# A change to a kernel

A Trainium2 kernel in raw Bass. Each change is traced through the code before it is run; then its result is given, and at the end why.

## The inputs

From the reference program:

~~~python
D_MODEL = 2048
BATCH = 1
SEQ = 256
DEPTH = 1
D_FF = 5632
A_HEADS = 8
A_HEAD_DIM = 128
Q_LORA = 512
KV_LORA = 256
IDX_HEADS = 16
IDX_DIM = 128
TOPK_MAX = 256
Q_BLOCK = 128
B_HEADS = 8
B_HEAD_DIM = 128
CONV_WIDTH = 4
CHUNK = 64
B_WIDTH = B_HEADS * B_HEAD_DIM
D_MIX = A_HEADS * A_HEAD_DIM + B_WIDTH
IN_SPLITS = (Q_LORA, KV_LORA, IDX_DIM, IDX_HEADS, B_WIDTH, B_WIDTH, B_WIDTH, B_WIDTH, B_HEADS, B_HEADS)
D_IN = sum(IN_SPLITS)
DEEPNORM_ALPHA = (2.0 * DEPTH) ** 0.25
DEEPNORM_BETA = (8.0 * DEPTH) ** -0.25
EPS = 1e-6
kernel_name = 'hybrid_dsa_gdn_macaron_block'
~~~

The reference program's inputs, by name, type and shape:

~~~text
x: float32 [1, 256, 2048]
ffn1_w_gate: float32 [1, 2048, 5632]
ffn1_w_up: float32 [1, 2048, 5632]
ffn1_w_down: float32 [1, 5632, 2048]
ln1_g: float32 [1, 2048]
ln1_b: float32 [1, 2048]
w_in: float32 [1, 2048, 5024]
q_norm_g: float32 [1, 512]
kv_norm_g: float32 [1, 256]
w_uq: float32 [1, 512, 8, 128]
w_uk: float32 [1, 8, 128, 256]
w_uv: float32 [1, 8, 256, 128]
w_q_idx: float32 [1, 512, 2048]
k_idx_ln_g: float32 [1, 128]
k_idx_ln_b: float32 [1, 128]
conv_w: float32 [1, 4, 3072]
a_log: float32 [1, 8]
dt_bias: float32 [1, 8]
o_norm_g: float32 [1, 128]
w_out: float32 [1, 2048, 2048]
ln2_g: float32 [1, 2048]
ln2_b: float32 [1, 2048]
ffn2_w_gate: float32 [1, 2048, 5632]
ffn2_w_up: float32 [1, 2048, 5632]
ffn2_w_down: float32 [1, 5632, 2048]
ln3_g: float32 [1, 2048]
ln3_b: float32 [1, 2048]
~~~

## The kernel

This version passes the check below. Parts that the changes do not touch are left out, as marked.

~~~python
from contextlib import ExitStack
import concourse.bass as bass
from concourse import mybir
ALU = mybir.AluOpType
ACT = mybir.ActivationFunctionType
F32 = mybir.dt.float32
F32R = mybir.dt.float32r
I32 = mybir.dt.int32
AX_X = mybir.AxisListType.X
P = 128
BANK = 512
EPS = 1e-6
ALPHA = 2.0 ** 0.25
UNIT_KT = 2
# ... lines 15 to 24 stand in the diff
def ring_place(u, units, slots):
    if slots != SPLIT_SLOTS:
        return u % slots
    back = {0: 0, 1: 2, 2: 1}[units % slots]
    middle = max(1, units // 2)
    steps_back = min(max(u - middle, 0), back)
    return (u - 2 * steps_back) % slots
class Stream:
    def __init__(self, phases):
        self.phases = phases
# ... lines 35 to 37 left out
        for ph in phases:
            self.base.append(at)
            self.loads.append(list(loads))
            at += ph.iters * ph.units
# ... lines 42 to 44 left out
    def uses(ph, s):
        return sum(ring_place(u, ph.units, RAW_SLOTS) == s for u in range(ph.units))
    def index(self, p, it, u):
        return it * self.phases[p].units + (self.base[p] + u)
    def loaded(self, p, it, u):
        n = self.phases[p].units
        if u >= n:
            it, u = it + 1, u - n
# ... lines 53 to 55 left out
    def freed(self, p, it, u, slots):
        n = self.phases[p].units
        over = u >= n
        if over:
            it, u = it + 1, u - n
# ... lines 61 to 76 left out
def hybrid_block(nc, x, ffn1_w_gate, ffn1_w_up, ffn1_w_down, ln1_g, ln1_b, w_in, q_norm_g, kv_norm_g,
                 w_uq, w_uk, w_uv, w_q_idx, k_idx_ln_g, k_idx_ln_b, conv_w, a_log, dt_bias, o_norm_g,
                 w_out, ln2_g, ln2_b, ffn2_w_gate, ffn2_w_up, ffn2_w_down, ln3_g, ln3_b, out):
    T = x.shape[1] // P
    D = x.shape[2]
    KT = D // P
    FF = ffn1_w_gate.shape[2]
    FT = FF // P
    QR = q_norm_g.shape[1]
    KR = kv_norm_g.shape[1]
    AH, AD = w_uq.shape[2], w_uq.shape[3]
    ID = k_idx_ln_g.shape[1]
    IH = w_q_idx.shape[2] // ID
# ... lines 90 to 93 left out
    S = T * P
    RT = KR // P
    QT = QR // P
    A_COLS = QR + KR + ID + IH
# ... lines 98 to 103 left out
    OUT_CHUNKS = D // BANK
    KU = KT // UNIT_KT
    DOWN_U = FT // UNIT_KT
# ... lines 107 to 109 left out
    F1GU, F1D, WA, WZ, WB, WC, WQI, WUQ, WO, F2GU, F2D = range(11)
    QI_CHUNKS, UQ_CHUNKS, QU = IH * ID // BANK, AH * AD // BANK, QT // UNIT_KT
    st = Stream([
        Phase("ffn1 gate and up", GATE_CHUNKS, 2 * KU, BANK),
        Phase("ffn1 down", OUT_CHUNKS, DOWN_U, BANK),
        Phase("w_in: latents and index key", A_ITERS, KU, A_W),
        Phase("w_in: end of z, a, b", 1, KU, C_W),
        Phase("w_in: q k v", B_ITERS, KU, BANK),
        Phase("w_in: z", C_ITERS, KU, C_W),
        Phase("w_q_idx", 1, QI_CHUNKS * QU, BANK),
        Phase("w_uq", 1, UQ_CHUNKS * QU, BANK),
        Phase("w_out", OUT_CHUNKS, KU, BANK),
        Phase("ffn2 gate and up", GATE_CHUNKS, 2 * KU, BANK),
        Phase("ffn2 down", OUT_CHUNKS, DOWN_U, BANK),
    ])
    n0 = {F1GU: 0, F1D: 11, WA: 15, WZ: 17, WB: 18, WC: 24, WQI: 27, WUQ: 31, WO: 33, F2GU: 37, F2D: 48}
    n1 = {F1GU: 0, F2GU: 11}
    with ExitStack() as ctx:
# ... lines 128 to 131 left out
        def mz(name, kb, shape, dt=F32):
            return at(name, MZ + int(kb * KB), shape, dt)
        raw = at("raw", base, [P, RAW_SLOTS, UNIT_KT, BANK])
        whi = at("whi", base + 32 * KB, [P, SPLIT_SLOTS, UNIT_KT, BANK], F32R)
        wlo = at("wlo", base + 44 * KB, [P, SPLIT_SLOTS, UNIT_KT, BANK], F32R)
# ... lines 137 to 150 stand in the diff
        not_ahead = mz("not_ahead", 47, [P, P])
        pair_mask = mz("pair_mask", 47.5, [P, 6, P])
        pair_quarter = mz("pair_quarter", 63.5, [P, 6, P // 2])
        ident_quarter = mz("ident_quarter", 65, [P, P // 2])
# ... lines 155 to 164 left out
        sqs = mz("sqs", 32.5, [P, 2, BANK])
# ... lines 166 to 226 left out
        acc0 = psum("acc0", [P, 2, BANK])
        acc1 = psum("acc1", [P, 2, BANK])
        tp = psum("tp", [P, 4, BANK])
# ... lines 230 to 238 left out
        hi_done, lo_done, unit_used = sem("hi_done"), sem("lo_done"), sem("unit_used")
# ... lines 240 to 245 left out
        def load_unit(sp, p, it, u, src):
            s = ring_place(u, st.phases[p].units, RAW_SLOTS)
            free = st.freed(p, it, u, RAW_SLOTS)
            if free is not None:
                wait(sp, lo_done, free)
            sp.dma_start(raw[:, s, :, 0:src.shape[2]], src).then_inc(raw_loaded[s], 16)
        def cut_width(p, u):
            return st.phases[p].width if u < st.phases[p].units else BANK
        def split_place(p, it, u):
            n = st.phases[p].units
# ... lines 256 to 271 stand in the diff
            n, w = st.phases[p].units, cut_width(p, u)
            hi, _, s, free = split_place(p, it, u)
            r = ring_place(u % n, n, RAW_SLOTS)
            act.wait_ge(raw_loaded[r], st.loaded(p, it, u))
            if free is not None:
                wait(act, unit_used, free)
            act.activation(hi[:, s, :, 0:w], raw[:, r, :, 0:w], ACT.Copy).then_inc(hi_done, 1)
        def split_lo(dve, p, it, u):
            n, w = st.phases[p].units, cut_width(p, u)
            hi, lo, s, _ = split_place(p, it, u)
            r = ring_place(u % n, n, RAW_SLOTS)
            dve.wait_ge(hi_done, st.index(p, it, u + 1))
            dve.tensor_tensor(lo[:, s, :, 0:w], raw[:, r, :, 0:w], hi[:, s, :, 0:w].bitcast(F32),
                              ALU.subtract).then_inc(lo_done, 1)
        def token_mm(pe, p, it, u, acc, half, stat, kt0, first, last):
            w_hi, w_lo, s, _ = split_place(p, it, u)
            width = st.phases[p].width
            o = acc[:, half, 0:width]
            for k in range(UNIT_KT):
                kt = kt0 + k
                hi = stat[:, kt, 0, half * P:half * P + P]
                lo = stat[:, kt, 1, half * P:half * P + P]
                pe.matmul(o, hi, w_hi[:, s, k, 0:width], start=first and k == 0, stop=False)
                pe.matmul(o, hi, w_lo[:, s, k, 0:width], start=False, stop=False)
                ins = pe.matmul(o, lo, w_hi[:, s, k, 0:width], start=False, stop=last and k == UNIT_KT - 1)
            return ins
        def unit_mm(pe, p, it, u, acc, free, n_chunk, moving, stat, kt0, first, last, a_done=None):
            n = st.phases[p].units
            s = ring_place(u, n, SPLIT_SLOTS)
            pe.wait_ge(lo_done, st.index(p, it, u + 1))
            for half in range(2):
                if first and n_chunk is not None:
                    wait(pe, free[half], n_chunk)
                if moving == "w":
                    ins = token_mm(pe, p, it, u, acc, half, stat, kt0, first, last)
                else:
                    for c in range(2):
                        cols = slice((2 * half + c) * P, (2 * half + c) * P + P)
                        o = acc[:, half, c * S:c * S + S]
                        for k in range(UNIT_KT):
                            hi, lo = stat[:, kt0 + k, 0, :], stat[:, kt0 + k, 1, :]
                            end = last and k == UNIT_KT - 1
                            pe.matmul(o, whi[:, s, k, cols], hi, start=first and k == 0 and c == 0,
                                      stop=False, skip_group_check=True)
                            pe.matmul(o, whi[:, s, k, cols], lo, start=False, stop=False,
                                      skip_group_check=True)
                            ins = pe.matmul(o, wlo[:, s, k, cols], hi, start=False, stop=end,
                                            skip_group_check=True)
# ... lines 320 to 332 stand in the diff
                    ins.then_inc(acc0a_done, 1)
        def halves(bank):
            return bank.rearrange("p (k s) -> p k s", k=2)
        def to_xT_first_pe(pe):
            for pair, landed in ((0, sem("x_first")), (1, sem("x_loaded0"))):
                pe.wait_ge(landed, 16)
                for t in range(T):
                    for k in range(2):
                        ins = pe.transpose(tp[:, pair, k * S + t * P:k * S + t * P + P],
                                           resid[:, t, (2 * pair + k) * P:(2 * pair + k + 1) * P], ident[:])
                ins.then_inc(sem("xT_ps"), 1)
        def to_xT_pe(pe, e, q):
# ... lines 345 to 349 left out
                pe.wait_ge(sem("xT_lo"), q - 1)
            for t in range(T):
                for k in range(4):
# ... lines 353 to 363 stand in the diff
            elif u in (1, 3, 5):
                to_xT_pe(pe, 0, (u + 1) // 2)
            if u == 0:
                pe.wait_ge(sem("xT_lo_first"), 1)
# ... lines 368 to 378 stand in the diff
            pe.wait_ge(sem("ln_out"), 2 * OUT_CHUNKS * (e - 1) + NORM_ORDER.index((q, t)) + 1)
            for k in range(4):
                ins = pe.transpose(quarter_bank(q, t)[:, k * P:k * P + P],
                                   resid[:, t, (4 * q + k) * P:(4 * q + k + 1) * P], ident[:])
            ins.then_inc(sem("xT_ps"), 1)
        def tile_to_xT_act(act, e, q, t):
            act.wait_ge(sem("xT_ps"), 5 + quarter_of(e, q, t))
            act.activation(xT[:, 4 * q:4 * q + 4, 0, t * P:t * P + P],
                           quarter_bank(q, t).rearrange("p (k s) -> p k s", k=4), ACT.Copy).then_inc(sem("xT_hi"), 1)
        def tile_to_xT_dve(dve, e, q, t):
            dve.wait_ge(sem("xT_hi"), 4 + quarter_of(e, q, t))
            dve.tensor_tensor(xT[:, 4 * q:4 * q + 4, 1, t * P:t * P + P],
                              quarter_bank(q, t).rearrange("p (k s) -> p k s", k=4),
                              xT[:, 4 * q:4 * q + 4, 0, t * P:t * P + P].bitcast(F32),
                              ALU.subtract).then_inc(sem("xT_lo"), 1)
        def entry_units(pe, e, p, n_chunk):
            def half_unit(u, half):
                q, n = u // 2, st.phases[p].units
                pe.wait_ge(lo_done, st.index(p, 0, u + 1))
                pe.wait_ge(sem("xT_lo"), 4 + quarter_of(e, q, half))
                if u == 0:
                    pe.wait_ge(acc0_free[half], n_chunk)
                ins = token_mm(pe, p, 0, u, acc0, half, xT, 2 * u, u == 0, u == KU - 1)
                if half == 1:
# ... lines 403 to 455 stand in the diff
        def to_xT_act(act, e, q):
            if q == 0:
                act.wait_ge(sem("xT_ps"), 1)
                act.activation(xT[:, 0:UNIT_KT, 0, :], halves(tp[:, 0]), ACT.Copy).then_inc(sem("xT_hi_first"), 1)
                split_first_hi(act)
                act.wait_ge(sem("xT_ps"), 2)
                act.activation(xT[:, UNIT_KT:4, 0, :], halves(tp[:, 1]), ACT.Copy).then_inc(sem("xT_hi"), 1)
                return
            act.wait_ge(sem("xT_ps"), q + 2)
            act.activation(xT[:, 4 * q:4 * q + 4, 0, :], tp_pair(q % 2), ACT.Copy).then_inc(sem("xT_hi"), 1)
# ... lines 466 to 469 left out
        def to_xT_dve(dve, e, q):
            if q == 0:
                dve.wait_ge(sem("xT_hi_first"), 1)
                dve.tensor_tensor(xT[:, 0:UNIT_KT, 1, :], halves(tp[:, 0]), xT[:, 0:UNIT_KT, 0, :].bitcast(F32),
# ... lines 474 to 476 left out
                dve.tensor_tensor(xT[:, UNIT_KT:4, 1, :], halves(tp[:, 1]), xT[:, UNIT_KT:4, 0, :].bitcast(F32),
# ... lines 478 to 480 left out
            dve.tensor_tensor(xT[:, 4 * q:4 * q + 4, 1, :], tp_pair(q % 2),
                              xT[:, 4 * q:4 * q + 4, 0, :].bitcast(F32), ALU.subtract).then_inc(sem("xT_lo"), 1)
        def entry_dve(dve, u):
            q = {2: 1, 4: 2, 6: 3}.get(u)
# ... lines 485 to 500 stand in the diff
                                     in1=ln_g[:, cols], op0=ALU.subtract, op1=ALU.mult).then_inc(sem("ln_mid"), 1)
# ... lines 502 to 523 stand in the diff
        def norm_pool(pool, e):
            for t in range(T):
                pool.wait_ge(sem("ln_var"), T * e + t + 1)
                pool.tensor_tensor(rstd[:, t:t + 1], rstd[:, t:t + 1], half_neg[:, t:t + 1], ALU.pow)\
                    .then_inc(sem("ln_rstd"), 1)
        GU, DN = [F1GU, F2GU], [F1D, F2D]
        EXITS, ENTRIES = (F1D, WO, F2D), (WA, F2GU)
        def load_first(sp, view):
            for k, landed in enumerate((sem("raw_first"), raw_loaded[0])):
                sp.dma_start(raw[:, 0, k, :], view[:, k, 0:BANK]).then_inc(landed, 16)
        def split_first_hi(act):
            for k, (landed, done) in enumerate(((sem("raw_first"), sem("first_split")), (raw_loaded[0], hi_done))):
                act.wait_ge(landed, 16)
                act.activation(whi[:, 0, k, :], raw[:, 0, k, :], ACT.Copy).then_inc(done, 1)
        def split_first_lo(dve):
            for k, (hi, done) in enumerate(((sem("first_split"), sem("first_split")), (hi_done, lo_done))):
                dve.wait_ge(hi, 1)
                dve.tensor_tensor(wlo[:, 0, k, :], raw[:, 0, k, :], whi[:, 0, k, :].bitcast(F32),
                                  ALU.subtract).then_inc(done, 1)
        def first_unit_mm(pe):
            for k in range(UNIT_KT):
                pe.wait_ge((sem("first_split"), lo_done)[k], 2 - k)
                for half in range(2):
                    hi = xT[:, k, 0, half * P:half * P + P]
                    lo = xT[:, k, 1, half * P:half * P + P]
# ... lines 549 to 552 left out
            ins.then_inc(unit_used, 1)
# ... lines 554 to 572 left out
        def hT_pe(pe, f, c):
            for half in range(2):
                pe.wait_ge(acc1_free[half], c + n1[GU[f]])
# ... lines 576 to 580 left out
        def hT_act(act, f, c):
            act.wait_ge(sem("hT_ps"), c + f * GATE_CHUNKS)
            act.activation(hT[:, bass.ds(4 * (c - 1), 4), 0, :], tp_pair(0), ACT.Copy).then_inc(sem("hT_hi"), 1)
# ... lines 584 to 588 left out
        def gate_times_up(dve, f, c):
            dve.wait_ge(unit_used, st.index(GU[f], c, 0))
# ... lines 591 to 593 left out
        def ffn_pe(pe, f):
            def gate_up(c, prev):
# ... lines 596 to 613 left out
                for u in range(KU):
                    unit_mm(pe, GU[f], c, KU + u, acc1, acc1_free, c + n1[GU[f]], "w", xT, 2 * u, u == 0,
# ... lines 616 to 619 left out
            def down(c, tail, units):
                for u in range(units):
                    if tail and u == 0:
                        pe.wait_ge(sem("hT_lo"), (f + 1) * GATE_CHUNKS - 1)
                    if tail and 4 * (GATE_CHUNKS - 1) == 2 * u:
                        pe.wait_ge(sem("hT_lo"), (f + 1) * GATE_CHUNKS)
                    unit_mm(pe, DN[f], c, u, acc0, acc0_free, c + n0[DN[f]], "w", hT, 2 * u, u == 0,
                            u == DOWN_U - 1, acc0a_done)
                    if tail and u == 3:
                        hT_pe(pe, f, GATE_CHUNKS)
# ... lines 630 to 637 stand in the diff
                    entry_splits_act(act, 2, GU[f])
                for u in range(LEAD if prev or f == 0 else KU, 2 * KU + LEAD):
                    split_hi(act, GU[f], c, u)
                    if not prev and f == 0:
# ... lines 642 to 648 left out
                    if u == KU + 1:
                        act.wait_ge(unit_used, st.index(GU[f], c, KU))
                        if prev or f > 0:
                            act.wait_ge(sem("hT_ps"), c + f * GATE_CHUNKS)
                        act.activation(gated[:], acc0[:], ACT.Tanh, scale=0.5).then_inc(sem("tanh_gate"), 1)
# ... lines 654 to 656 left out
            def down(c, tail, lead):
                for u in range(LEAD, DOWN_U + lead):
                    split_hi(act, DN[f], c, u)
                    if u == 6 and tail:
                        hT_act(act, f, GATE_CHUNKS)
# ... lines 662 to 668 stand in the diff
                dve.wait_ge(acc0a_done, c + (n0[p] + 1))
            else:
                dve.wait_ge(unit_used, st.index(p, c, in_phase))
            dve.scalar_tensor_tensor(out=resid[:, t, cols], in0=acc0[:, t], scalar=scale,
                                     in1=resid[:, t, cols], op0=ALU.mult, op1=ALU.add)\
               .then_inc(acc0_free[t], 1)
            dve.wait_ge(acc0_free[t], c + (n0[p] + 1))
            if isinstance(c, int):
                where = stats[:, t, c]
            else:
                where = stats[:, t, bass.ds(c, 1), :].rearrange("p a s -> p (a s)")
            dve.bn_stats(where, resid[:, t, cols]).then_inc(sem("stats"), 1)
        def into_resid(dve, p, c, scale, in_phase):
            for t in range(T):
                resid_tile(dve, p, c, scale, in_phase, t)
        def ffn_dve(dve, f, last):
            def gate_up(c, prev):
# ... lines 686 to 689 left out
                for u in range(LEAD if prev or f == 0 else KU, 2 * KU + LEAD):
                    split_lo(dve, GU[f], c, u)
# ... lines 692 to 695 left out
                    if u == KU + 1:
                        dve.wait_ge(sem("tanh_gate"), c + (f * GATE_CHUNKS + 1))
                        for t in range(T):
                            dve.scalar_tensor_tensor(out=gated[:, t], in0=gated[:, t], scalar=1.0, in1=acc0[:, t],
# ... lines 700 to 703 left out
            def down(c, tail, lead):
                if tail:
                    gate_times_up(dve, f, GATE_CHUNKS)
                for u in range(LEAD, DOWN_U + lead):
                    split_lo(dve, DN[f], c, u)
                    if u == 6 and tail:
                        hT_dve(dve, f, GATE_CHUNKS)
                if isinstance(c, int) and c == OUT_CHUNKS - 1:
                    exit_tiles(dve, 2 * f, DN[f], 0.25 / ALPHA)
                else:
                    into_resid(dve, DN[f], c, 0.25 / ALPHA, DOWN_U)
# ... lines 715 to 721 stand in the diff
        CAUSAL_FILL, TAKEN = -3e38, -3.3e38
        G8 = BH // 2
        GROUPS = [(t, hh) for t in range(T) for hh in range(2)]
        SQ_ORDER = [(i, t, hh) for i in (1, 0) for t, hh in GROUPS]
# ... lines 726 to 729 left out
        UPPER, LOWER = slice(0, HALF), slice(HALF, P)
        QUARTERS = (UPPER, LOWER)
        NAMES = ["xa", "ax", "spl", "sp", "beta", "tb", "g", "eg", "ekd", "gc", "rq", "rk",
                 "c1", "c2", "c3", "vbs", "qs", "qs2", "sso", "ro", "co", "lk"]
        assert len(NAMES) <= 24
        def sm(name):
            return small[:, NAMES.index(name)]
# ... lines 737 to 740 left out
        def heads4(bank):
            return bank.rearrange("p (h c) -> p h c", h=G8)
        def heads8(bank):
            return bank.rearrange("p (h c) -> p h c", h=BH)
# ... lines 745 to 769 left out
        def y_ups(lvl, t):
            done = T * (lvl - 1) + t + 1
            return done + (t + 1 if lvl == LEVELS else T if lvl > LEVELS else 0)
        def mixer_loads(sp):
            in_v = w_in[0].rearrange("(k p) n -> p k n", p=P)
            for p, iters, width, col0 in ((WA, A_ITERS, A_W, 0), (WZ, 1, C_W, A_COLS + 3 * BW + C_ITERS * C_W),
                                          (WB, B_ITERS, BANK, A_COLS), (WC, C_ITERS, C_W, A_COLS + 3 * BW)):
# ... lines 777 to 781 left out
            for p, view, chunks in ((WQI, qi_v, QI_CHUNKS), (WUQ, uq_v, UQ_CHUNKS)):
                for j in range(chunks):
                    for u in range(QU):
                        load_unit(sp, p, 0, j * QU + u, view[:, 2 * u:2 * u + 2, j * BANK:(j + 1) * BANK])
            out_v = w_out[0].rearrange("(k p) n -> p k n", p=P)
            with sp.Fori(0, OUT_CHUNKS) as c:
                for u in range(KU):
                    load_unit(sp, WO, c, u, out_v[:, 2 * u:2 * u + 2, bass.ds(c * BANK, BANK)])
        def mixer_pool(pool):
            pool.wait_ge(unit_used, st.index(WA, 0, 0))
            for dst, src, n in ((cq_g, q_norm_g, QR), (ckv_g, kv_norm_g, KR), (ki_g, k_idx_ln_g, ID),
                                (ki_b, k_idx_ln_b, ID)):
# ... lines 794 to 799 stand in the diff
            pool.tensor_scalar(rs[:, 0], ss[:, 0], 1.0 / QR, EPS, ALU.mult, ALU.add).then_inc(sem("lat_rs"), 1)
            pool.tensor_scalar(rs[:, 1], ss[:, 1], 1.0 / KR, EPS, ALU.mult, ALU.add).then_inc(sem("lat_rs"), 1)
            pool.tensor_scalar(rs[:, 2], kmv[:, :, 1], EPS, None, ALU.add).then_inc(sem("lat_rs"), 1)
# ... lines 803 to 849 left out
                pool.tensor_tensor(kb[:, n % 2], group(ktok, t, hh), sm_group("c1", t, hh), ALU.mult)\
# ... lines 851 to 860 left out
            for lvl in range(1, LEVELS + 1):
# ... lines 862 to 872 left out
                if lvl == 1:
                    pool.wait_ge(unit_used, st.index(WQI, 0, 0))
# ... lines 875 to 903 left out
            pool.wait_ge(unit_used, st.index(WO, 2, 0))
# ... lines 905 to 926 left out
        def mixer_act(act):
            def read_acc0(p, c, units, dst, col0=0):
                for t in range(T):
                    if t == 0:
                        act.wait_ge(acc0a_done, c + (n0[p] + 1))
                    else:
                        act.wait_ge(unit_used, st.index(p, c, units))
# ... lines 934 to 945 left out
            def latent_squares(t):
                act.wait_ge(acc0_free[t], n0[WZ])
# ... lines 948 to 960 left out
            def qkv_chunk(c, prev):
# ... lines 962 to 971 left out
                for half in range(2):
                    if half == 0:
                        act.wait_ge(acc0a_done, c + (n0[WB] + 1))
                    else:
                        act.wait_ge(unit_used, st.index(WB, c, KU))
                    act.activation(xs[:, 2 * half:2 * half + 2, TAPS - 1:], halves(acc0[:, half]), ACT.Copy)\
                       .then_inc(acc0_free[half], 1)
# ... lines 979 to 989 left out
            for c in range(C_ITERS):
                for u in range(LEAD, KU + LEAD):
# ... lines 992 to 996 left out
                    if i == 3:
                        act.activation(ckvT[:], halves(tp[:, 2]), ACT.Copy).then_inc(sem("latT"), 1)
                        act.activation(kidxT[:], tp[:, 3, 0:S], ACT.Copy).then_inc(sem("latT"), 1)
# ... lines 1000 to 1031 left out
            for w in range(LATENT_UNITS):
                p, u = latent_stage(w)
                split_hi(act, p, 0, u + LEAD)
                if u % QU == QU - 1:
                    j, dst = u // QU, (qidxT if p == WQI else qT)
                    for half in range(2):
                        if half == 0:
                            act.wait_ge(acc0a_done, n0[p] + j + 1)
                        else:
                            act.wait_ge(unit_used, st.index(p, 0, u + 1))
                        act.activation(dst[:, 4 * j + 2 * half:4 * j + 2 * half + 2, :], halves(acc0[:, half]),
                                       ACT.Copy).then_inc(acc0_free[half], 1)
# ... lines 1044 to 1055 left out
                if 1 <= w < 5:
                    t, cols = (w - 1) // 2, slice(BANK * ((w - 1) % 2), BANK * ((w - 1) % 2) + BANK)
                    act.wait_ge(acc0_free[t], n0[WQI])
                    wait(act, sem("z"), w - 2)
                    act.activation(thz[:, w % 2], zab[:, t, cols], ACT.Tanh, scale=0.5).then_inc(sem("thz"), 1)
# ... lines 1061 to 1077 left out
            def four(name, done, b, dst, acc, scale=1.0):
                act.wait_ge(sem(name + "_ps"), done)
# ... lines 1080 to 1091 left out
            act.activation(o_first[:], all_heads(acc0), ACT.Copy).then_inc(sem("o_out"), 1)
# ... lines 1093 to 1097 left out
            act.activation(o_state[:], all_heads(acc0), ACT.Copy).then_inc(sem("o_out"), 1)
# ... lines 1099 to 1106 left out
            def oT_hi(h):
                act.wait_ge(sem("oT_ps"), h + 1)
                act.activation(xT[:, h, 0, :], o_bank(h), ACT.Copy).then_inc(sem("oT_hi"), 1)
# ... lines 1110 to 1118 left out
            split_hi(act, WO, 0, 3)
            for q in range(2):
                act.wait_ge(sem("yT_ps"), q + 1)
                act.activation(xT[:, AH + 4 * q:AH + 4 * q + 4, 0, :], yT_banks(q), ACT.Copy)\
                   .then_inc(sem("y_hi"), 1)
            for u in range(4, KU + LEAD):
                split_hi(act, WO, 0, u)
# ... lines 1126 to 1132 stand in the diff
            act.wait_ge(sem("delta_gains"), 48)
            act.activation(sm("ax"), sm("ax"), ACT.Exp, scale=-1.0).then_inc(sem("gate_act"), 1)
            act.activation(alog[:], alog[:], ACT.Exp).then_inc(sem("gate_act"), 1)
            act.activation(sm("tb"), zab[:, :, BW + BH:BW + 2 * BH], ACT.Tanh, scale=0.5)\
               .then_inc(sem("gate_act"), 1)
        def pT_bank(i, key_tile):
            return (tp[:, 2 + key_tile], tp[:, key_tile])[i - 1]
        def mixer_dve(dve):
            entry_splits_dve(dve, 1, WA)
            for u in range(KU, KU + LEAD):
                split_lo(dve, WA, 0, u)
            with dve.Fori(1, A_ITERS) as c:
                for u in range(LEAD, KU + LEAD):
                    split_lo(dve, WA, c, u)
            key = slice(QR + KR, QR + KR + ID)
            def key_stats():
                for t in range(T):
                    dve.wait_ge(acc0_free[t], n0[WZ])
                for t in range(T):
                    dve.bn_stats(kstats[:, t], lat[:, t, key]).then_inc(sem("k_stats"), 1)
# ... lines 1153 to 1155 left out
                dve.tensor_scalar(widx[:], lat[:, :, QR + KR + ID:A_COLS], W_SCALE, None, ALU.mult)\
# ... lines 1157 to 1176 left out
            def conv(c, half, steps):
                dve.wait_ge(acc0_free[half], c + (n0[WB] + 1))
                for step in steps:
                    tap = TAPS - 1 - step
                    for j in (2 * half, 2 * half + 1):
# ... lines 1182 to 1186 left out
                        else:
                            dve.wait_ge(sem("conv_sum"), c * 16 + 8 * half + 2 * (step - 1) + j % 2 + 1)
# ... lines 1189 to 1242 left out
            def factors():
                dve.wait_ge(sem("qk_r"), 2)
                dve.wait_ge(sem("beta"), 1)
                dve.tensor_tensor(sm("c1"), sm("rk"), sm("beta"), ALU.mult).then_inc(sem("factors"), 1)
# ... lines 1247 to 1250 left out
                dve.tensor_tensor(sm("c2"), sm("c1"), sm("eg"), ALU.mult).then_inc(sem("factors"), 1)
                dve.scalar_tensor_tensor(out=sm("qs2"), in0=sm("qs"), scalar=1.0 / BD, in1=sm("qs"), op0=ALU.mult,
                                         op1=ALU.mult).then_inc(sem("factors"), 1)
            def kk_times_decay(n):
# ... lines 1255 to 1257 left out
                for rows, cols in ((UPPER, slice(0, P)), (LOWER, LOWER)):
                    heads = slice(G8 * hh, G8 * hh + G8)
                    dve.tensor_tensor(aT[rows, t, heads, 0:cols.stop - cols.start], heads4(v_bank(n))[rows, :, cols],
                                      dT[rows, t, heads, cols], ALU.mult).then_inc(sem("kk_m"), 1)
# ... lines 1262 to 1315 left out
            for w in range(LATENT_UNITS):
# ... lines 1317 to 1332 left out
                if 2 <= w < 10:
                    i = (w - 2) % 4
                    t, cols = i // 2, slice(BANK * (i % 2), BANK * (i % 2) + BANK)
# ... lines 1336 to 1467 left out
            split_lo(dve, WO, 0, 3)
            for q in range(2):
                dve.wait_ge(sem("y_hi"), q + 1)
                rows = xT[:, AH + 4 * q:AH + 4 * q + 4, :, :]
                dve.tensor_tensor(rows[:, :, 1, :], yT_banks(q), rows[:, :, 0, :].bitcast(F32), ALU.subtract)\
                   .then_inc(sem("y_lo"), 1)
            for u in range(4, KU + LEAD):
                split_lo(dve, WO, 0, u)
            into_resid(dve, WO, 0, 1.0 / ALPHA, KU)
            with dve.Fori(1, OUT_CHUNKS - 1) as c:
# ... lines 1478 to 1484 stand in the diff
            def latent_unit(c, u):
                unit_mm(pe, WA, c, u, acc0, acc0_free, c + n0[WA], "w", xT, 2 * u, u == 0, u == KU - 1, acc0a_done)
            entry_units(pe, 1, WA, n0[WA])
# ... lines 1488 to 1490 left out
            for u in range(KU):
                unit_mm(pe, WZ, 0, u, acc0, acc0_free, n0[WZ], "w", xT, 2 * u, u == 0, u == KU - 1, acc0a_done)
            with pe.Fori(0, B_ITERS) as c:
                for u in range(KU):
                    unit_mm(pe, WB, c, u, acc0, acc0_free, c + n0[WB], "x", xT, 2 * u, u == 0, u == KU - 1,
                            acc0a_done)
            pe.wait_ge(sem("lat_norm"), 3 * T)
            for t in range(T):
                for k in range(QT):
                    pe.transpose(tp_pair(0)[:, k, t * P:t * P + P], lat[:, t, k * P:k * P + P], ident[:])
                for k in range(RT):
                    pe.transpose(halves(tp[:, 2])[:, k, t * P:t * P + P], ckv[:, t, k * P:k * P + P], ident[:])
                ins = pe.transpose(tp[:, 3, t * P:t * P + P], lat[:, t, QR + KR:QR + KR + ID], ident[:])
# ... lines 1504 to 1656 left out
            for half in range(2):
                pe.wait_ge(acc0_free[half], n0[WO])
# ... lines 1659 to 1742 left out
            for h in range(AH):
# ... lines 1744 to 1746 left out
                bank = olat_bank(h)
                for r in range(RT):
                    rc = slice(r * P, r * P + P)
                    pe.matmul(bank[:, r, 0:P], ckv[:, 0, rc], pT0[:, h, 0:P], start=True, stop=True)
                    pe.matmul(bank[:, r, P:S], ckv[:, 0, rc], pT0[:, h, P:S], start=True, stop=False)
                    ins = pe.matmul(bank[:, r, P:S], ckv[:, 1, rc], pT1[:, h, :], start=False, stop=True)
# ... lines 1753 to 1756 left out
            def out_unit(c, u):
                unit_mm(pe, WO, c, u, acc0, acc0_free, c + n0[WO], "w", xT, 2 * u, u == 0, u == KU - 1, acc0a_done)
# ... lines 1759 to 1770 left out
                else:
                    pe.wait_ge(sem("y_lo"), (2 * u - AH) // 4 + 1)
                out_unit(0, u)
# ... lines 1774 to 1782 stand in the diff
            x_v = x[0].rearrange("(t p) d -> p t d", p=P)
            def load_x(q):
                first = BANK // 2 if q == 0 else q * BANK
                sp.dma_start(resid[:, :, first:(q + 1) * BANK], x_v[:, :, first:(q + 1) * BANK])\
                  .then_inc(sem(f"x_loaded{q}"), 16)
            sp.dma_start(resid[:, :, 0:BANK // 2], x_v[:, :, 0:BANK // 2]).then_inc(sem("x_first"), 16)
            ffn_loads(sp, 0, ffn1_w_gate[0], ffn1_w_up[0], ffn1_w_down[0], load_x)
            mixer_loads(sp)
# ... lines 1791 to 1799 stand in the diff
        @block.gpsimd
        def _(pool):
            pool.memset(ident[:], 1.0).then_inc(sem("ident"), 1)
# ... lines 1803 to 1806 left out
            pool.wait_ge(unit_used, st.index(F1D, OUT_CHUNKS - 1, KT // UNIT_KT))
# ... lines 1808 to 1810 left out
            pool.wait_ge(unit_used, st.index(F2D, OUT_CHUNKS - 1, KT // UNIT_KT))
# ... lines 1812 to 1814 left out
        def _(act):
            act.dma_start(cw_rows[:], conv_w[0].rearrange("a (t p) -> (a t) p", p=P)).then_inc(sem("cw_rows"), 16)
            to_xT_act(act, 0, 0)
            for u in range(1, LEAD):
                split_hi(act, F1GU, 0, u)
# ... lines 1820 to 1823 left out
        def _(dve):
# ... lines 1825 to 1831 left out
        def _(pe):
# ... lines 1833 to 1856 left out
~~~

## The check

Each version is built for the chip and then run in the instruction-level simulator with its race detector on. The run must end, and the outputs must be finite and agree with the reference within bounds. A version can fail by a data race, a semaphore race, a deadlock, NaN or inf, wrong values, a read of memory that it has not written, or a refusal by the build. The simulator fills memory that was never written with NaN and refuses most reads of bytes that still belong to an earlier tile. The race detector takes semaphore waits and drains, with what follows from them, as order. Queue order serves between TensorE's matmuls and transposes, except in the row-tile case below; on another engine it does not order a compute instruction's write after an earlier compute instruction's read, whatever the distance. It also counts as data races, when nothing orders them, two engines on one PSUM bank and 32-partition quadrant, reads included; two matmuls from different row tiles of one tiling mode into one bank and quadrant; and two Pool instructions in which different Q7 cores both read or both write the same 16 partitions, the cores being counted from each operand's start partition. A wait on an engine's compute instruction covers its earlier compute instructions. Most reads of SBUF or PSUM bytes last written under another tensor's name are refused, padding included.

## Change 1, to the kernel above

~~~diff
--- before.py
+++ after.py
@@ -15,10 +15,11 @@
 RAW_SLOTS = 8
 SPLIT_SLOTS = 3
 LEAD = 2
-STAGGER = 3
+EDGES = 6
+LAST_STAGGER = 6
 KEPT = 64
 KB = 1024
-START_WAIT, NORM_WAIT = 6, 6
+START_WAIT = 6
 class Phase:
     def __init__(self, name, iters, units, width):
         self.name, self.iters, self.units, self.width = name, iters, units, width
@@ -137,14 +138,14 @@
         xT = at("xT", base + 56 * KB, [P, KT, 2, S], F32R)
         resid = at("resid", base + 88 * KB, [P, T, D])
         hT = mz("hT", 0, [P, FT, 2, S], F32R)
-        edge_hi = mz("edge_hi", 16, [P, STAGGER, UNIT_KT, BANK], F32R)
-        edge_lo = mz("edge_lo", 28, [P, STAGGER, UNIT_KT, BANK], F32R)
+        edge_hi = mz("edge_hi", 16, [P, EDGES, UNIT_KT, BANK], F32R)
+        edge_lo = mz("edge_lo", 40, [P, EDGES, UNIT_KT, BANK], F32R)
         gated = mz("gated", 88, [P, T, BANK])
         ln_g = mz("ln_g", 0, [P, D])
         ln_b = mz("ln_b", 8, [P, D])
         qkvT = mz("qkvT", 0, [P, CONV_TILES, S])
         zab = mz("zab", 24, [P, T, Z_COLS])
-        lat = mz("lat", 32.5, [P, T, A_COLS])
+        lat = mz("lat", 90.5, [P, T, A_COLS])
         xs = mz("xs", 40, [P, 4, S + TAPS - 1])
         up_to = mz("up_to", 45, [P, P])
         later = mz("later", 45.5, [P, P])
@@ -256,16 +257,17 @@
             if p in EXITS and isinstance(it, int) and it == st.phases[p].iters - 1:
                 if u >= n:
                     s = u - n
-                    last = max(v for v in range(n - STAGGER) if ring_place(v, n, SPLIT_SLOTS) == s)
-                    return whi, wlo, s, st.index(p, it, last + 1)
-                if u >= n - STAGGER:
-                    return edge_hi, edge_lo, u - n + STAGGER, st.index(p, it, 0 if p == WO else 10)
+                    last = [v for v in range(n - EDGES) if ring_place(v, n, SPLIT_SLOTS) == s]
+                    return whi, wlo, s, st.index(p, it, last[-1] + 1 if last else 0)
+                if u >= n - EDGES:
+                    return edge_hi, edge_lo, u - n + EDGES, st.index(p, it, 0 if p == WO else n - EDGES)
             if p in ENTRIES and isinstance(it, int) and it == 0:
-                if STAGGER <= u < 2 * STAGGER:
-                    return edge_hi, edge_lo, u - STAGGER, st.index(p, it, u - 2 * STAGGER + 1)
+                if SPLIT_SLOTS <= u < SPLIT_SLOTS + EDGES and u < n:
+                    return edge_hi, edge_lo, u - SPLIT_SLOTS, st.index(p, it, u - SPLIT_SLOTS - EDGES + 1)
                 if u < n:
                     s = ring_place(u, n, SPLIT_SLOTS)
-                    last = [v for v in range(u) if ring_place(v, n, SPLIT_SLOTS) == s and not STAGGER <= v < 2 * STAGGER]
+                    last = [v for v in range(u) if ring_place(v, n, SPLIT_SLOTS) == s
+                            and not SPLIT_SLOTS <= v < SPLIT_SLOTS + EDGES]
                     return whi, wlo, s, st.index(p, it, last[-1] + 1) if last else None
             return whi, wlo, ring_place(u % n, n, SPLIT_SLOTS), st.freed(p, it, u, SPLIT_SLOTS)
         def split_hi(act, p, it, u):
@@ -320,13 +322,15 @@
                 if half == 0 and last and a_done is not None:
                     ins.then_inc(a_done, 1)
             ins.then_inc(unit_used, 1)
-        def exit_units(pe, p, stat):
+        def exit_units(pe, p, stat, by_tile, entry):
             n, it = st.phases[p].units, st.phases[p].iters - 1
             for half in range(2):
-                for u in range(n - STAGGER, n):
+                for u in range(n - by_tile, n):
                     if half == 0:
                         pe.wait_ge(lo_done, st.index(p, it, u + 1))
-                    ins = token_mm(pe, p, it, u, acc0, half, stat, 2 * u, False, u == n - 1)
+                    if half == 1 and entry and u >= n - 2:
+                        tile_to_xT_pe(pe, entry, u - n + 2, 0)
+                    ins = token_mm(pe, p, it, u, acc0, half, stat, 2 * u, u == 0, u == n - 1)
                     if half == 1:
                         ins.then_inc(unit_used, 1)
                 if half == 0:
@@ -353,11 +357,6 @@
                     ins = pe.transpose(tp[:, 2 * (q % 2) + k // 2, (k % 2) * S + t * P:(k % 2) * S + t * P + P],
                                        resid[:, t, (4 * q + k) * P:(4 * q + k + 1) * P], ident[:])
             ins.then_inc(sem("xT_ps"), 1)
-        def keep_warm(pe, p, bank, times):
-            s = ring_place(0, st.phases[p].units, SPLIT_SLOTS)
-            pe.wait_ge(lo_done, st.index(p, 0, 1))
-            for _ in range(times):
-                pe.matmul(bank, whi[:, s, 0, 0:P], whi[:, s, 1, :], start=True, stop=True)
         def entry_pe(pe, u):
             if u == 0:
                 to_xT_pe(pe, 0, 0)
@@ -368,11 +367,11 @@
             else:
                 pe.wait_ge(sem("xT_lo"), u // 2 + 1)
         def quarter_of(e, q, t):
-            return 2 * OUT_CHUNKS * (e - 1) + T * q + t + 1
+            return 2 * OUT_CHUNKS * (e - 1) + NORM_ORDER.index((q, t)) + 1
         def quarter_bank(q, t):
-            return tp[:, (T * q + t) % 4]
+            return tp[:, NORM_ORDER.index((q, t)) % 4]
         def tile_to_xT_pe(pe, e, q, t):
-            if e == 1 and T * q + t < 4:
+            if e == 1 and NORM_ORDER.index((q, t)) < 4:
                 pe.wait_ge(sem("xT_lo"), 4)
             else:
                 pe.wait_ge(sem("xT_lo"), 4 + quarter_of(e, q, t) - 4)
@@ -403,53 +402,56 @@
                     ins.then_inc(unit_used, 1)
                 elif u == KU - 1:
                     ins.then_inc(acc0a_done, 1)
-            tile_to_xT_pe(pe, e, 0, 0)
-            keep_warm(pe, p, tp[:, 3], NORM_WAIT)
-            half_unit(0, 0)
+            for u in range(3):
+                half_unit(u, 0)
             tile_to_xT_pe(pe, e, 0, 1)
-            half_unit(1, 0)
-            for q in range(OUT_CHUNKS):
-                if q > 0:
-                    half_unit(2 * q, 0)
-                    half_unit(2 * q + 1, 0)
-                if q < OUT_CHUNKS - 1:
-                    tile_to_xT_pe(pe, e, q + 1, 0)
-                half_unit(2 * q, 1)
-                half_unit(2 * q + 1, 1)
-                if q < OUT_CHUNKS - 1:
-                    tile_to_xT_pe(pe, e, q + 1, 1)
+            half_unit(3, 0)
+            half_unit(0, 1)
+            tile_to_xT_pe(pe, e, 1, 1)
+            half_unit(1, 1)
+            tile_to_xT_pe(pe, e, 2, 0)
+            half_unit(2, 1)
+            half_unit(3, 1)
+            tile_to_xT_pe(pe, e, 2, 1)
+            half_unit(4, 0)
+            half_unit(5, 0)
+            tile_to_xT_pe(pe, e, 3, 0)
+            half_unit(4, 1)
+            half_unit(5, 1)
+            tile_to_xT_pe(pe, e, 3, 1)
+            for half in range(2):
+                half_unit(6, half)
+                half_unit(7, half)
         def entry_splits_act(act, e, p):
+            split_hi(act, p, 0, 3)
             tile_to_xT_act(act, e, 0, 0)
+            tile_to_xT_act(act, e, 1, 0)
+            split_hi(act, p, 0, 4)
             tile_to_xT_act(act, e, 0, 1)
-            tile_to_xT_act(act, e, 1, 0)
-            split_hi(act, p, 0, 3)
+            split_hi(act, p, 0, 5)
             tile_to_xT_act(act, e, 1, 1)
-            split_hi(act, p, 0, 4)
             tile_to_xT_act(act, e, 2, 0)
-            split_hi(act, p, 0, 5)
+            split_hi(act, p, 0, 6)
             tile_to_xT_act(act, e, 2, 1)
-            split_hi(act, p, 0, 6)
+            split_hi(act, p, 0, 7)
             tile_to_xT_act(act, e, 3, 0)
-            split_hi(act, p, 0, 7)
             tile_to_xT_act(act, e, 3, 1)
         def entry_splits_dve(dve, e, p):
             norm_tile(dve, e - 1, 0, 1)
             norm_tile(dve, e - 1, 1, 1)
             tile_to_xT_dve(dve, e, 0, 1)
+            split_lo(dve, p, 0, 4)
             norm_tile(dve, e - 1, 2, 0)
-            tile_to_xT_dve(dve, e, 1, 0)
-            split_lo(dve, p, 0, 3)
             tile_to_xT_dve(dve, e, 1, 1)
+            split_lo(dve, p, 0, 5)
+            tile_to_xT_dve(dve, e, 2, 0)
             norm_tile(dve, e - 1, 2, 1)
-            split_lo(dve, p, 0, 4)
-            tile_to_xT_dve(dve, e, 2, 0)
+            tile_to_xT_dve(dve, e, 2, 1)
+            split_lo(dve, p, 0, 6)
             norm_tile(dve, e - 1, 3, 0)
-            split_lo(dve, p, 0, 5)
-            tile_to_xT_dve(dve, e, 2, 1)
+            split_lo(dve, p, 0, 7)
+            tile_to_xT_dve(dve, e, 3, 0)
             norm_tile(dve, e - 1, 3, 1)
-            split_lo(dve, p, 0, 6)
-            tile_to_xT_dve(dve, e, 3, 0)
-            split_lo(dve, p, 0, 7)
             tile_to_xT_dve(dve, e, 3, 1)
         def tp_pair(i):
             return tp[:, 2 * i:2 * i + 2, :].rearrange("p b (k s) -> p (b k) s", k=2)
@@ -485,16 +487,14 @@
             if q is not None:
                 to_xT_dve(dve, 0, q)
         NORM_ORDER = [(0, 0), (1, 0), (0, 1), (1, 1), (2, 0), (2, 1), (3, 0), (3, 1)]
-        LAST_ORDER = [(0, 0), (1, 0), (2, 0), (3, 0), (0, 1), (1, 1), (2, 1), (3, 1)]
+        LAST_PIECES = [(0, 0, 1024), (0, 1024, 2048), (1, 0, 1024), (1, 1024, 1536), (1, 1536, 2048)]
         def norm_variance(dve, e, t):
             dve.wait_ge(sem("stats"), T * OUT_CHUNKS * e + T * (OUT_CHUNKS - 1) + t + 1)
             dve.bn_aggr(mv[:, t], stats[:, t]).then_inc(sem("ln_mv"), 1)
             dve.wait_ge(sem("ln_mv"), T * e + t + 1)
             dve.tensor_scalar(rstd[:, t:t + 1], mv[:, t, 1:2], EPS / ALPHA ** 2, None, ALU.add)\
                .then_inc(sem("ln_var"), 1)
-        def norm_tile(dve, e, q, t):
-            cols = slice(q * BANK, q * BANK + BANK)
-            done = T * OUT_CHUNKS * e + (LAST_ORDER if e == 2 else NORM_ORDER).index((q, t)) + 1
+        def norm_columns(dve, e, t, cols, done):
             dve.wait_ge(sem("ln_rstd"), T * e + t + 1)
             dve.wait_ge(sem("ln_gains"), 32 * (e + 1))
             dve.scalar_tensor_tensor(out=resid[:, t, cols], in0=resid[:, t, cols], scalar=mv[:, t, 0:1],
@@ -502,22 +502,28 @@
             dve.wait_ge(sem("ln_mid"), done)
             dve.scalar_tensor_tensor(out=resid[:, t, cols], in0=resid[:, t, cols], scalar=rstd[:, t:t + 1],
                                      in1=ln_b[:, cols], op0=ALU.mult, op1=ALU.add).then_inc(sem("ln_out"), 1)
+        def norm_tile(dve, e, q, t):
+            norm_columns(dve, e, t, slice(q * BANK, q * BANK + BANK), T * OUT_CHUNKS * e + NORM_ORDER.index((q, t)) + 1)
+        def last_pieces(dve, t):
+            for n, (tile, c0, c1) in enumerate(LAST_PIECES):
+                if tile == t:
+                    norm_columns(dve, 2, t, slice(c0, c1), 2 * T * OUT_CHUNKS + n + 1)
         def exit_tiles(dve, e, p, scale):
-            c = OUT_CHUNKS - 1
-            resid_tile(dve, p, c, scale, KU if p == WO else DOWN_U, 0)
+            c, units = OUT_CHUNKS - 1, KU if p == WO else DOWN_U
+            resid_tile(dve, p, c, scale, units, 0)
             norm_variance(dve, e, 0)
-            norm_tile(dve, e, 0, 0)
+            if e < 2:
+                norm_tile(dve, e, 0, 0)
+                norm_tile(dve, e, 1, 0)
+                tile_to_xT_dve(dve, e + 1, 0, 0)
+                tile_to_xT_dve(dve, e + 1, 1, 0)
+                split_lo(dve, ENTRIES[e], 0, 3)
+            else:
+                last_pieces(dve, 0)
+            resid_tile(dve, p, c, scale, units, 1)
+            norm_variance(dve, e, 1)
             if e == 2:
-                norm_tile(dve, e, 1, 0)
-            resid_tile(dve, p, c, scale, KU if p == WO else DOWN_U, 1)
-            if e < 2:
-                tile_to_xT_dve(dve, e + 1, 0, 0)
-            norm_variance(dve, e, 1)
-            if e < 2:
-                norm_tile(dve, e, 1, 0)
-            else:
-                for q, t in LAST_ORDER[2:]:
-                    norm_tile(dve, e, q, t)
+                last_pieces(dve, 1)
         def norm_gains(pool, g, b):
             for dst, src in ((ln_g, g), (ln_b, b)):
                 pool.dma_start(dst[:], src.to_broadcast([P, D])).then_inc(sem("ln_gains"), 16)
@@ -630,8 +636,9 @@
             down(0, True, DOWN_U)
             with pe.Fori(1, OUT_CHUNKS - 1) as c:
                 down(c, False, DOWN_U)
-            down(OUT_CHUNKS - 1, False, DOWN_U - STAGGER)
-            exit_units(pe, DN[f], hT)
+            by_tile = (EDGES, LAST_STAGGER)[f]
+            down(OUT_CHUNKS - 1, False, DOWN_U - by_tile)
+            exit_units(pe, DN[f], hT, by_tile, (1, None)[f])
         def ffn_act(act, f, last):
             def gate_up(c, prev):
                 if not prev and f > 0:
@@ -662,7 +669,7 @@
             down(0, True, LEAD)
             with act.Fori(1, OUT_CHUNKS - 1) as c:
                 down(c, False, LEAD)
-            down(OUT_CHUNKS - 1, False, 0 if last else STAGGER)
+            down(OUT_CHUNKS - 1, False, 0 if last else SPLIT_SLOTS)
         def resid_tile(dve, p, c, scale, in_phase, t):
             cols = bass.ds(c * BANK, BANK)
             if t == 0:
@@ -715,7 +722,7 @@
             down(0, True, LEAD)
             with dve.Fori(1, OUT_CHUNKS - 1) as c:
                 down(c, False, LEAD)
-            down(OUT_CHUNKS - 1, False, 0 if last else STAGGER)
+            down(OUT_CHUNKS - 1, False, 0 if last else SPLIT_SLOTS)
         NEG = -1e30
         SOFTMAX = [(0, slice(0, AH)), (1, slice(0, AH // 2)), (1, slice(AH // 2, AH))]
         EXPS = (AH, AH + AH // 2, 2 * AH)
@@ -794,6 +801,7 @@
                 pool.dma_start(dst[:], src.to_broadcast([P, n])).then_inc(sem("latent_gains"), 16)
             for dst, src, n in ((alog, a_log, BH), (dtb, dt_bias, BH), (og, o_norm_g, BD)):
                 pool.dma_start(dst[:], src.to_broadcast([P, n])).then_inc(sem("delta_gains"), 16)
+            pool.wait_ge(unit_used, st.index(WZ, 0, 0))
             pool.memset(xs[:, :, 0:TAPS - 1], 0.0).then_inc(sem("xs_th_free"), 1)
             pool.wait_ge(sem("lat_ss"), 2 * T)
             pool.wait_ge(sem("k_mv"), T)
@@ -1126,7 +1134,7 @@
             with act.Fori(1, OUT_CHUNKS - 1) as c:
                 for u in range(LEAD, KU + LEAD):
                     split_hi(act, WO, c, u)
-            for u in range(LEAD, KU + STAGGER):
+            for u in range(LEAD, KU + SPLIT_SLOTS):
                 split_hi(act, WO, OUT_CHUNKS - 1, u)
         def gate_exps(act):
             act.wait_ge(sem("gate_in"), 2)
@@ -1478,7 +1486,7 @@
                 for u in range(LEAD, KU + LEAD):
                     split_lo(dve, WO, c, u)
                 into_resid(dve, WO, c, 1.0 / ALPHA, KU)
-            for u in range(LEAD, KU + STAGGER):
+            for u in range(LEAD, KU + SPLIT_SLOTS):
                 split_lo(dve, WO, OUT_CHUNKS - 1, u)
             exit_tiles(dve, 1, WO, 1.0 / ALPHA)
         def mixer_pe(pe):
@@ -1774,9 +1782,9 @@
             with pe.Fori(1, OUT_CHUNKS - 1) as c:
                 for u in range(KU):
                     out_unit(c, u)
-            for u in range(KU - STAGGER):
+            for u in range(KU - EDGES):
                 out_unit(OUT_CHUNKS - 1, u)
-            exit_units(pe, WO, xT)
+            exit_units(pe, WO, xT, EDGES, 2)
         block = ctx.enter_context(nc.Block())
         @block.sync
         def _(sp):
@@ -1791,9 +1799,9 @@
             ffn_loads(sp, 1, ffn2_w_gate[0], ffn2_w_up[0], ffn2_w_down[0], None)
             out_v = out[0].rearrange("(t p) d -> p t d", p=P)
             stores = 0
-            for n, (q, t) in enumerate(LAST_ORDER):
+            for n, (t, c0, c1) in enumerate(LAST_PIECES):
                 sp.wait_ge(sem("ln_out"), 2 * T * OUT_CHUNKS + n + 1)
-                cols = slice(q * BANK, q * BANK + BANK)
+                cols = slice(c0, c1)
                 sp.dma_start(out_v[:, t, cols], resid[:, t, cols]).then_inc(sem("stored"), 16)
                 stores += 16
             sp.wait_ge(sem("stored"), stores)
~~~

### Trace

1. Hunks in order.
- Constants: `STAGGER`/`NORM_WAIT` go; `EDGES = 6` and `LAST_STAGGER = 6` arrive.
- `edge_hi` spans 16..40 KB of MZ, `edge_lo` 40..64; `lat` moves to 90.5.
- `split_place`: new edge ranges and waits.
- `exit_units`: `by_tile`, `entry`, two transposes inside half 1. `keep_warm` is removed.
- `quarter_of`/`quarter_bank` follow `NORM_ORDER` (banks `tp[0..3]`).
- `entry_units` and both `entry_splits_*` are reordered.
- The last norm runs in `LAST_PIECES`; `exit_tiles` is reordered.
- FFN and WO lead counts become `SPLIT_SLOTS` (3 as before); Pool gains a wait before the `xs` memset; the stores follow `LAST_PIECES`.

2. Edges against `hT` in F1D and F2D. A slot is 2*512*4 = 4 KB, so six are 24 KB. `hT` has 2 KB per kt, 4 KB per unit, so the edges cover units 4..15. `DOWN_U` is 22. Units 16..21 wait for `st.index(p, it, n - EDGES)`, sixteen units of the last chunk used. Units 0..15 are then read, and units 16..21 read `hT` at 64..88 KB, outside the edges. ACT waits on `unit_used` and DVE on ACT's `hi_done`, so both writes are ordered. The gains at 0..16 KB, loaded after 8 units, touch units 0..3 only.

3. Units 22..24 go to `whi` slots 0, 1, 2. For n = 22, `ring_place` gives 13→0, 14→1, 15→2, so the waits are 14, 15, 16. Nothing from 16 up uses `whi`. For WO, n = 8, `range(2)` gives units 0 and 1 for slots 0 and 1. Slot 2 has an empty list and waits `index(p, it, 0)`; its last reader is unit 7 of chunk 2 (5%3 = 2), covered by that count.

4. Is 40..64 KB free at the last WO chunk? The WO edge wait is all of chunk 2 used. Chunk 0 on PE needs the attention and `y_lo` results, so the mixer computation feeding `xT` precedes it. `up_to`, `pair_mask` and the head of `pair_quarter` (63.5..65) are inputs to that computation. The printed dependency chain leaves no later reader.

5. Entry slots. WA units 3..7 use edge 0..4. Unit 3 waits `index(p, 0, -5)`: five units short of the base, hence exit unit n-6, the reader of edge 0, is done. Unit 7 waits base-1, exit unit n-2, edge 4. F2GU has 16 units; unit 8 uses edge 5 and waits base+0, exit unit n-1. Unit 9 (slot 1) waits 2, unit 10 (slot 0) waits 1, unit 11 (slot 1) waits 10, unit 12 (slot 2) waits 3: each is the last reader of that slot in `whi`. Reads go through `token_mm`, which calls the same `split_place`. In F2GU `hT` tiles 0..3 (0..8 KB) are written first, in chunk 1, and the edge bytes only later.

6. Can the transposes inside half 1 hang? For F1D, PE runs half 1 of 16..19, then needs `ln_out` ≥ 1. DVE's chain is `resid_tile` 0 (on `acc0a_done`, raised after half 0), variance, Pool's rstd, `norm_tile` (0,0) and (1,0); none needs half 1. Next, `tile_to_xT_dve(0,0)` needs ACT's copy. ACT first does `split_hi` 3, needing base-5, raised by half 1 of unit 16, before any transpose. `xT_ps` stands at 5, becomes 6, and ACT waits 5+1. `xT_hi` 5 and `xT_lo` 5 follow. The (1,0) transpose comes before unit 21, giving 7, 6, 6. Only then does DVE wait for all units in `resid_tile` 1. No cycle.

7. Does ACT overwrite `xT` under WO's half 1? Tile 0 writes columns 0..127; half 1 reads `half * P`, columns 128..255. Half 0's reads precede the transpose on PE, whose completion `xT_ps` gates ACT. Tile 1 is transposed after the whole exit. Disjoint columns close it.

8. Banks. `NORM_ORDER` indices 0..7 use `tp` 0,1,2,3,0,1,2,3. For e=1, index 4 waits `xT_lo` ≥ 5, exactly tile 0 drained by DVE. For e=2, index 0 waits 9 against 12 already counted; the mixer's later `tp` readers are behind `y_lo`. Neither engine reads a bank PE is writing, and `acc0` halves are separate banks. A transpose clears bits only in its own `tp` bank, by the Trainium skill's PSUM page on zero regions, so the open `acc0[:,1]` group survives. `start` is `u == 0`, reached in `out_unit` or `down`, never in the exit, so there is no double start.

9. Entry order. PE transposes (0,0),(1,0),(0,1),(1,1),(2,0),(2,1),(3,0),(3,1); ACT and DVE copies and the norms match. Middle trip: PE at `tile_to_xT_pe(2,1)` needs `ln_out` 6. DVE first does (1,1), `split_lo` 5 and (2,0); ACT has split 5 and copied both, and PE already issued (2,0). Last: (3,1) needs `ln_out` 8, after `split_lo` 7 and DVE's (3,0), whose ACT copy follows split 7; PE issued (3,0) earlier. `unit_used` rises in order 0..7 in half 1, and `acc0a_done` once at (7,0). Half 1 of unit 0 waits `acc0_free[1]`, given before norm (0,1). It closes.

10. WA data against early mixer writes. `xs` lies at 40..45, inside `edge_lo`; Pool now waits `index(WZ, 0, 0)`, all WA units done. `lat` is 2*912*4 = 7296 bytes, 90.5..97.6 KB, clear of the edges. It overlaps `gated` (88..92), last read for `hT` before F1D's tail. ACT writes `lat` before its readers wait on `acc0_free`/`lat_norm`. Occupants of 92..97.6 and the homes of `cq_g` and the other gains are in left-out lines. The masks at 45..50.5 and 63.5 are not shown being built. Between the new wait and `lat_ss` nothing else is issued, and whatever Pool does afterwards is after WA.

11. Removed names: the printed call of `keep_warm` is gone, as is its `lo_done` wait, which `half_unit` repeats. Left-out lines could still name it; nothing printed does.

12. Last norm. Pieces: tile 0 [0,1024),[1024,2048); tile 1 [0,1024),[1024,1536),[1536,2048). All columns are covered. DVE waits `ln_mid` 17..21; stores wait `ln_out` 17..21 in the same order and the end waits 80. Operands stay in SBUF at fp32.

13. Weighing. No printed line yields a fault. The riskiest new access is `edge_lo` over 40..64 KB while the mixer starts; the `xs` memset is closed by `pool.wait_ge(unit_used, st.index(WZ, 0, 0))`. The remaining doubt is unprinted placements around `lat` and the gains. The forecast is a pass.

Verdict before the run: it passes the check (chance of passing: 80 in 100).

### Result

The version passed the check.

## Why change 1 passed

A near version failed with a data race:

~~~text
RaceCondition: Single-core race (core 0)
WRITE(lat_62) without proper synchronization with prior op READ(edge_hi_55) which is PE instruction #3420, but this WRITE is only synchronized with PE instructions through #3417.
Prior Instruction I-6533 :  PE Matmult out=[dt.float32@acc0_set+512:[[1024, 128], [1, 456]]] in=[dt.float32r@edge_hi_55_set+4096:[[6144, 128], [1, 456]], dt.float32r@xT_52_set+7552:[[8192, 128], [1, 128]]] start_tensor_calc=False stop_tensor_calc=False tile_size=(128, 128) tile_position=(0, 0) 
[cut]
~~~

From that version to this one:

~~~diff
--- before.py
+++ after.py
@@ -17,5 +17,5 @@
 LEAD = 2
 EDGES = 6
-LAST_STAGGER = 7
+LAST_STAGGER = 6
 KEPT = 64
 KB = 1024
@@ -146,5 +146,5 @@
         qkvT = mz("qkvT", 0, [P, CONV_TILES, S])
         zab = mz("zab", 24, [P, T, Z_COLS])
-        lat = mz("lat", 32.5, [P, T, A_COLS])
+        lat = mz("lat", 90.5, [P, T, A_COLS])
         xs = mz("xs", 40, [P, 4, S + TAPS - 1])
         up_to = mz("up_to", 45, [P, P])
~~~

The easiest place to break was `lat` beside the wider edge buffers. `edge_hi` now spans 16 to 40 KB of MZ. WA's unit 7 uses edge slot 4, at 32 to 36 KB. `read_acc0` waits only for `acc0a_done` when t == 0, and `entry_units` raises that after `half_unit(7, 0)`, before unit 7's half 1.

In the near version `lat` began at 32.5 KB. The message's read is `edge_hi_55_set+4096`, which is slot 4, k = 0 (1024 elements a slot). `acc0_set+512` is half 1. `xT_52_set+7552` is kt 14, lo, half 1. That is the third matmul of unit 7's half 1, #3420, and the write was ordered only through #3417, which fits the last matmul of unit 6's half 1, since `entry_units` runs half 0 of units 6 and 7 and then half 1 of both. The writer is likely the t = 0 copy into `lat`, whose first 456 columns cover 32.5 to about 34.3 KB.

Here `lat = mz("lat", 90.5, [P, T, A_COLS])` occupies 7296 bytes, up to 97.625 KB, past `edge_lo`'s end at 64 KB, so that early copy meets no edge reader. The rule, from the message: a write over bytes still read by PE needs a wait covering that PE instruction. The same diff also changes `LAST_STAGGER`. The message ties nothing to it, and that edit alone was not run.

On a chip. No chip run of this version is shown, and a pass in the simulator leaves that open.

The trace in hindsight. The forecast was right. Step 10 decided it, with `lat` "90.5..97.6 KB, clear of the edges"; it did not trace the half-0 copy against unit 7's half 1, and step 13 named `edge_lo` over 40..64 KB as the riskiest new access, though the near version raced in `edge_hi`.

Step 10 is false where it says `gated` was "last read for `hT` before F1D's tail": `down(0, True, DOWN_U)` calls `hT_pe(pe, f, GATE_CHUNKS)` after unit 3, inside F1D's tail chunk. That is still before WA.

The slot, wait and semaphore counts of steps 2, 3, 5, 6, 8, 9 and 12 recount correctly. Steps 4, 8 and 10 leaned partly on left-out lines for the masks, the mixer's `tp` readers, and the neighbours of `lat` and the gains. The pass settles those doubts for the simulator.

To carry over. When a buffer is enlarged over a region shared by byte offset, compare its new span with every tensor there, and check writers released after only one half of a matmul phase against the other half's weight reads.
